# A change to a kernel

A Trainium2 kernel in raw Bass. Each change is traced through the code before it is run; then its result is given, and at the end why.

## The inputs

From the reference program:

~~~python
D_MODEL = 1024
BATCH = 1
SEQ = 256
DEPTH = 2
N_A = DEPTH // 2
N_B = DEPTH - N_A
HEAD_DIM = 64
CHUNK = 128
N_SG = 12
SG_WIDTH = N_SG * HEAD_DIM
DIL_PAIRS = ((128, 1), (512, 4), (2048, 16))
HEADS_PER_DIL = 4
N_DIL_HEADS = HEADS_PER_DIL * len(DIL_PAIRS)
DIL_Q_WIDTH = N_DIL_HEADS * HEAD_DIM
DIL_OUT_WIDTH = HEADS_PER_DIL * HEAD_DIM
N_MEM = 256
MEM_HEADS = 4
MEM_WIDTH = MEM_HEADS * HEAD_DIM
N_EXPERTS = 16
N_EXPERT_GROUPS = 4
EXPERTS_PER_GROUP = N_EXPERTS // N_EXPERT_GROUPS
TOP_K = 2
D_EXPERT = 1024
MOE_BLOCK = 128
ALPHA = (2 * DEPTH) ** 0.25
BETA = (8 * DEPTH) ** -0.25
LN_EPS = 1e-5
ATT_SCALE = 1.0 / math.sqrt(HEAD_DIM)
RET_HEADS = 8
RET_DK = 64
RET_DV = 128
RET_CHUNK = 128
RET_THETA = 10000.0
DSA_HEADS = 8
DSA_DIM = 64
ROT_DIM = DSA_DIM // 4
ROPE_THETA = 500000.0
IDX_HEADS = 4
IDX_DIM = 64
TOPK_MAX = 256
Q_BLOCK = 128
RWKV_HEADS = 8
RWKV_DIM = 64
DECAY_LORA = 64
AAA_LORA = 64
GATE_LORA = 128
RWKV_GN_EPS = 64e-5
D_FF = 2816
RMS_EPS = 1e-6
def setup_inputs(seed=0):
    out = dict(first_inputs(seed))
    for name, value in second_inputs(seed + 1).items():
        if name != "x":
            out[name + "_2"] = value
    return out
def setup_inputs(seed=0):
    import zlib
    import numpy as np
    out = dict(_drawn_inputs(seed))
    spreads = {}
    factors = {'sg_ln_g': 7.659,
     'sg_ln_b': 3.231,
     'norm_ffa_2': 2.7,
     'rwkv_w2_2': 8.0,
     'rwkv_a0_2': 2.848,
     'rwkv_k_k_2': 26.378,
     'rwkv_k_a_2': 5.21,
     'rwkv_ln_w_2': 16.819,
     'rwkv_ln_b_2': 23.986,
     'norm_ffb_2': 4.198,
     'norm_final_2': 22.842}
    for name, (base, spread) in spreads.items():
        noise = np.random.default_rng([zlib.crc32(name.encode()), seed]).standard_normal(out[name].shape)
        drawn = base * np.exp(spread * noise) if base else spread * noise
        out[name] = __import__('jax').numpy.asarray(drawn.astype(out[name].dtype))
    for name, factor in factors.items():
        out[name] = (out[name] * factor).astype(out[name].dtype)
    return out
~~~

## The kernel

This version passes the check below. Parts that the changes do not touch are left out, as marked.

~~~python
from contextlib import ExitStack
import math
import numpy as np
import concourse.bass as bass
from concourse import mybir
F32 = mybir.dt.float32
F32R = mybir.dt.float32r
I32 = mybir.dt.int32
ALU = mybir.AluOpType
ACT = mybir.ActivationFunctionType
AX = mybir.AxisListType
P = 128
D = 1024
KC = D // P
# ... lines 15 to 36 left out
LN_EPS, RMS_EPS, GN_EPS = 1e-5, 1e-6, 64e-5
SCALE = 1.0 / math.sqrt(HD)
NEG = -1e30
PAD_LOW = -3e38
MARK = 3e38
DECAY = math.exp(-0.5)
# ... lines 43 to 49 stand in the diff
DQ, DKV, DKI = 3072, 3584, 3840
RW = 4036
GATE = 5828
RW_CHUNKS = 14
PV_ROWS = {"rwkv_mu": 14, "rwkv_a0": 4, "rwkv_k_k": 4, "rwkv_k_a": 4, "rwkv_r_k": 4,
# ... lines 55 to 60 left out
PV_STEP = P // LAYERS
TURN = {
    "moe0": {
# ... lines 64 to 66 left out
        ("g", "jobs"): 48, ("g", "pieces"): 24, ("g", "half"): 18,
        ("sp", "jobs"): 48,
    },
    "moe1": {
# ... lines 71 to 73 left out
        ("g", "jobs"): 48, ("g", "pieces"): 24, ("g", "half"): 18,
# ... lines 75 to 77 left out
def constants():
# ... lines 79 to 81 left out
    one = {}
    one["ident"] = np.eye(P, dtype=f)
    one["before"] = (s < t).astype(f)
    one["ones"] = np.ones((P, P), f)
    one["zeros"] = np.zeros((P, P), f)
    one["iota"] = np.broadcast_to(np.arange(CAP, dtype=f), (P, CAP))
    one["causal_qp"] = (s <= t).astype(f)
    q = (i[:, None, None] + P * np.arange(T)[None, :, None])
    k = np.arange(SEQ)[None, None, :]
    one["reldist"] = (k - q).astype(f).reshape(P, -1)
    for d in DILATIONS:
        ok = (k <= q) & ((q - k) % d == 0) & ((q - k) // d <= DIL_WINDOW)
        one[f"dil{d}"] = np.where(ok, 0.0, NEG).astype(f).reshape(P, -1)
    two = {}
    two["ident"] = one["ident"]
# ... lines 97 to 104 left out
    while m < CH:
        lv.append(((sc // (2 * m) == tc // (2 * m)) & (sc % (2 * m) < m) & (tc % (2 * m) >= m)).astype(f))
# ... lines 107 to 123 left out
    for part in (one, two):
        at, n, cols = {}, 0, []
        for name, v in part.items():
            at[name] = (n, n + v.shape[1])
            n += v.shape[1]
            cols.append(np.ascontiguousarray(v, f))
        out.append((at, np.ascontiguousarray(np.concatenate(cols, 1))))
    return out
class Counter:
    def __init__(self, semaphore, step=1, start=0):
        self.semaphore, self.step, self.n, self.base = semaphore, step, start, 0
    def value(self, n):
        v = n * self.step
        return v if isinstance(self.base, int) and self.base == 0 else self.base + v
# ... lines 138 to 142 left out
class Ring:
# ... lines 144 to 149 left out
    def value(self, turn, step=1):
        v = turn * step
        return v if isinstance(self.rounds, int) and self.rounds == 0 else self.rounds * step + v
def build(nc, a, out, regions=("A", "moe0", "B", "moe1", "two"), layers_two=LAYERS):
    (c1_at, _), (c2_at, _) = constants()
    NC = max(max(v[1] for v in c1_at.values()), max(v[1] for v in c2_at.values()))
    with ExitStack() as ctx:
# ... lines 157 to 160 left out
        def sb_twice(name, shape):
# ... lines 162 to 164 left out
            return x, nc.alloc_sbuf_tensor_at(name + "_parts", shape, F32R, offset=at)
        ring, ring_parts = sb_twice("weight_ring", [P, SLOTS, 2048])
        X = sb("x_tok", [P, T, D])
        XT, XH = sb_twice("x_chan", [P, KC, SEQ])
        H, H_parts = sb_twice("h_tok", [P, T, D])
        GB = sb("norm_gain_bias", [P, 2, D])
        C = sb("tables", [P, NC + 512])
# ... lines 172 to 174 left out
        def view(at, *shape, of=W):
            size = int(np.prod(shape))
            assert at + size <= ARENA, (at, shape)
            v = of[:, at:at + size]
            if len(shape) == 2:
                v = v.rearrange("p (a b) -> p a b", b=shape[1])
            elif len(shape) == 3:
                v = v.rearrange("p (a b c) -> p a b c", b=shape[1], c=shape[2])
            elif len(shape) == 4:
                v = v.rearrange("p (a b c d) -> p a b c d", b=shape[1], c=shape[2], d=shape[3])
            return v
        class Layout:
            def __init__(self, at=0):
                self.at = at
            def __call__(self, *shape, of=W):
                v = view(self.at, *shape, of=of)
                self.at += int(np.prod(shape))
                return v
        def tab(at, name, *shape):
            lo, hi = at[name]
            v = C[:, lo:hi]
# ... lines 196 to 198 left out
        ident = tab(c1_at, "ident")
# ... lines 200 to 206 left out
        RING_OF = {"A": RAW, "moe0": EXPERT_SLOTS, "B": RAW, "moe1": EXPERT_SLOTS, "two": RAW}
        SEMS = {r: stage_semaphores("_" + r, slots) for r, slots in RING_OF.items()}
        s_full, s_free, s_slot, s_acc_full, s_acc_free, s_used, s_v2p, s_a2p, s_v2a, s_a2v = SEMS["A"]
        def use(semaphores):
            nonlocal s_full, s_free, s_slot, s_acc_full, s_acc_free, s_used, s_v2p, s_a2p, s_v2a, s_a2v
            s_full, s_free, s_slot, s_acc_full, s_acc_free, s_used, s_v2p, s_a2p, s_v2a, s_a2v = semaphores
# ... lines 213 to 219 left out
        s_exp = sem("sparse_exponentials")
# ... lines 221 to 224 left out
        s_spare = [sem(f"spare_rows_loaded{i}") for i in range(SPARES)]
        s_load = {n: sem(f"loaded_{n}") for n in
                  ("norms", "x", "mem", "tables1", "tables2", "ident", "sgw", "router", "brouter", "gb", "rows", "lora", "w0")}
        s_out = sem("stored")
        block = ctx.enter_context(nc.Block())
        class Engine:
# ... lines 231 to 271 left out
            def leave(self, turns):
                steps = TURN[self.tag]
                for k, v in self.all():
# ... lines 275 to 283 left out
                    else:
                        v.base = self.fold(turns, per * v.step, self.old[k]) if per else self.old[k]
            def fold(self, turns, per, old):
                if isinstance(turns, int) and isinstance(old, int):
# ... lines 288 to 293 left out
            def high(self, in_h=False):
# ... lines 295 to 297 left out
                before = self.in_high.get(buf)
                self.in_high[buf] = self.jobs.n
                return buf, before
            def skip(self, k=1):
                self.pieces.n += k
            def take(self):
                return self.pieces.take()[0]
            def filled(self):
                return self.pieces.value((self.pieces.n - 1) // BANKS + 1)
# ... lines 307 to 310 left out
        class Tensor(Engine):
# ... lines 312 to 320 left out
            def transposes(self, blocks):
                b = self.take()
                self.e.wait_ge(s_free[b], self.emptied())
                for lo, src, rows, cols in blocks:
                    last = nc.tensor.transpose(ps[0:cols, b, lo:lo + rows], src, ident[0:rows, 0:rows])
                last.then_inc(s_full[b], 1)
                return b
            def to_channels(self, src, n_chunks, first=0):
                for c in range(first, n_chunks, 2):
                    self.transposes([(j * SEQ + t * P, src[:, t, (c + j) * P:(c + j + 1) * P], P, P)
                                     for j in range(min(2, n_chunks - c)) for t in range(T)])
            def gemm_tok(self, act, kc=KC, n=BLK, col=0, width=None, slot=None, first_inc=None):
                if slot is None:
                    slot = self.job()
                    self.e.wait_ge(s_slot[slot], self.landed())
# ... lines 336 to 338 left out
                w = ring[:, slot, :kc * width].rearrange("p (k n) -> p k n", n=width)
# ... lines 340 to 346 left out
                return slot
            def gemm_chan(self, act, ready=None):
                slot = self.job()
                self.e.wait_ge(s_slot[slot], self.landed())
                b = self.take()
                self.e.wait_ge(s_free[b], self.emptied())
                w = ring[:, slot, :].rearrange("p (k n) -> p k n", n=BLK)
# ... lines 354 to 360 left out
        class Stream(Engine):
            before = None
            def stage(self, name):
                if name != "A":
                    self.before = (s_used, self.jobs)
                super().stage(name)
            def wait_slot(self, held=()):
                if self.jobs.n > self.jobs.size:
                    self.e.wait_ge(s_used, self.in_use())
                elif held:
# ... lines 371 to 375 left out
                    self.e.wait_ge(used, n if isinstance(r, int) and r == 0 else r * old.size + n)
            def load(self, src, n, width):
                s, r = self.jobs.take()
                self.wait_slot(() if self.before is None else (s,))
                self.e.dma_start(ring[:, s, :n * width].rearrange("p (k n) -> p k n", n=width),
                                 src.rearrange("(k p) n -> p k n", p=P)).then_inc(s_slot[s], 16)
            def in_use(self):
                n = self.jobs.n
                r = self.jobs.rounds
                return n if isinstance(r, int) and r == 0 else r * self.jobs.size + n
            def blocks(self, w, lo, hi):
                for c in range(lo, hi, BLK):
                    self.load(w[:, c:min(c + BLK, hi)], KC, min(BLK, hi - c))
            def empty(self, jobs):
                for _ in range(jobs):
                    s, r = self.jobs.take()
                    self.e.wait_ge(s_used, self.in_use())
                    self.e.sem_inc(s_slot[s], 16)
            def pad(self):
                self.empty(-self.jobs.n % self.jobs.size)
        class Relay(Engine):
            def freed(self, jobs=1, pieces=1):
# ... lines 398 to 401 left out
                self.e.sem_inc(s_used, jobs)
            def pad(self):
# ... lines 404 to 406 left out
                if k:
# ... lines 408 to 410 left out
                    self.e.sem_inc(s_used, k)
# ... lines 412 to 428 left out
        def tiny(*shape):
            size = int(np.prod(shape))
            lo = tiny_at[0]
            tiny_at[0] += size
            assert tiny_at[0] <= 1152
            r = small[:, lo:lo + size]
# ... lines 435 to 445 left out
        CAT, CAT_H = view(lay.at, KC, SEQ), lay(KC, SEQ, of=W_parts)
        CAT_L, X_L, MEM_H, MEM_L = (view(lo, KC, SEQ, of=W_parts) for lo in (3584, 5632, 0, 7680))
# ... lines 448 to 452 left out
        lay = Layout(after_mem)
        XG, PM, PG, PGT = lay(KC, P), lay(T, P), lay(T, P), lay(SEQ)
        work = lay.at
        SILU, HG, HT, YD = lay(2, 2 * BLK), lay(D), lay(KC, P), lay(D)
        EXPERT_ROWS = [ring[:, i, :].rearrange("p (k n) -> p k n", n=D) for i in range(SLOTS)] + \
# ... lines 458 to 465 stand in the diff
        SGB = tiny(N_SG)
        NORMS = (("ln1_g", 0), ("ln1_b", 0), ("ln1_g", 1), ("ln1_b", 1), ("ln2_g", 0), ("ln2_b", 0))
        NORM_COLS = tiny(len(NORMS) * KC)
        NORM_ROWS = sb("norm_rows", [len(NORMS) * KC, P])
        TOP2, LOW2, BEST = tiny(T * GROUPS, 2), tiny(T * GROUPS, 2), tiny(T * GROUPS)
# ... lines 471 to 481 left out
        ones_t = tab(c1_at, "ones")
        BUF = {"scores": SBUFF, "ptr": PTR}
        B_X_L, B_CAT_L = view(0, KC, SEQ, of=W_parts), view(11776, 4, SEQ, of=W_parts)
        DIL_P = view(5632, 4, T, SEQ)
        DIL_BIAS = [view(lo, T, SEQ) for lo in (2560, 3072, *range(7680, 9728, 512), *range(18432, 21504, 512))]
        DIL_RATES = view(7680, 3, 2 * SEQ)
# ... lines 488 to 495 left out
        pe, v, s, g, sp = (Tensor(nc.tensor, "pe"), Lanes(nc.vector, "v"), Lanes(nc.scalar, "s"),
                           Relay(nc.gpsimd, "g"), Stream(nc.sync, "sp"))
# ... lines 498 to 500 left out
        def copy_channels(en, mine, dst, n_chunks, gain=None, bias=None):
            for i, c in enumerate(range(0, n_chunks, 2)):
                if i % 2 != mine:
                    en.skip()
                    continue
# ... lines 506 to 508 left out
                for j in range(m):
                    src, o = ps[:, b, j * SEQ:(j + 1) * SEQ], dst[:, c + j, :]
                    if gain is not None:
                        if mine:
                            last = nc.vector.tensor_scalar(o, src, gain[:, c + j:c + j + 1], bias[:, c + j:c + j + 1],
                                                           ALU.mult, ALU.add)
                        else:
                            last = nc.scalar.activation(o, src, ACT.Identity, scale=gain[:, c + j:c + j + 1],
                                                        bias=bias[:, c + j:c + j + 1])
                    elif mine:
                        last = nc.vector.tensor_copy(o, src)
                    else:
                        last = nc.scalar.activation(o, src, ACT.Copy)
                last.then_inc(s_free[b], 1)
        def pe_turn_tokens(src=H, ready=None):
            entry = pe.pieces.n
            banks = [pe.take() for _ in range(KC // 2)]
            for t in range(T):
                pe.e.wait_ge(ready or s_v2p, pe.c["x" if ready else "v2p"].next())
                for i, b in enumerate(banks):
                    if t == 0:
                        pe.e.wait_ge(s_free[b], pe.pieces.value((entry + i) // BANKS + 1))
                    for j in range(2):
                        c = 2 * i + j
                        last = nc.tensor.transpose(ps[:, b, j * SEQ + t * P:j * SEQ + (t + 1) * P],
                                                   src[:, t, c * P:(c + 1) * P], ident)
# ... lines 535 to 550 left out
        def v_scores(heads, probs, bias=None, settle=True):
            for h in heads:
                b = v.take()
                v.e.wait_ge(s_full[b], v.filled())
                if bias is None:
# ... lines 556 to 558 left out
                    continue
# ... lines 560 to 568 left out
            if bias is not None:
# ... lines 570 to 599 left out
        def pe_values(heads, probs, val, out_head, first, final, bank0=4):
            if first:
# ... lines 602 to 604 left out
            for h in heads:
                total[out_head(h)] = total.get(out_head(h), 0) + 1
            def values(h, i, n):
# ... lines 608 to 610 left out
                for jt in range(T):
                    last = pe.mm(at, val(h, jt), BUF["ptr"][:, i % 2, jt, :], start=(jt == 0 and o not in done_in),
                                 stop=(jt == T - 1 and done_in.get(o, 0) == total[o] - 1))
                done_in[o] = done_in.get(o, 0) + 1
                return last
            held = None
            for i, h in enumerate(heads):
# ... lines 618 to 626 left out
        def s_values(heads):
            for i, h in enumerate(heads):
# ... lines 629 to 678 left out
        def s_load_gb(gain, bias, n, wait=True):
            if wait:
                s.e.wait_ge(s_v2a, s.c["v2a"].next())
            for j, x in enumerate((gain, bias) if bias is not None else (gain,)):
                s.e.dma_start(GB[:, j, 0:n], x.partition_broadcast(P)).then_inc(s_load["gb"], 16)
# ... lines 684 to 721 left out
        left = {}
        def v_left(t):
            b, full, count, free = left[t]
            v.e.wait_ge(full, count)
# ... lines 726 to 730 left out
        def v_add_experts(l, between=None):
            for t in range(T):
                v.e.wait_ge(SEMS[f"moe{l}"][3], t + 1)
# ... lines 734 to 801 left out
        def s_a():
            s.e.dma_start(C[:, 0:P], a["tables1"][:, 0:P]).then_inc(s_load["ident"], 16)
            s.e.dma_start(H[:, :, :], a["mem"].rearrange("(t p) n -> p t n", p=P)).then_inc(s_load["mem"], 16)
# ... lines 805 to 839 left out
        def v_a():
# ... lines 841 to 874 left out
            v_norm(UG[:, :, SG:2 * SG], SG, LN_EPS, GB[:, 0, 0:SG], GB[:, 1, 0:SG])[-1].then_inc(s_v2p, 1)
# ... lines 876 to 922 left out
        def sp_a():
# ... lines 924 to 927 left out
            sp.e.dma_start(C[:, P:a["tables1"].shape[1]], a["tables1"][:, P:]).then_inc(s_load["tables1"], 16)
# ... lines 929 to 953 left out
        def pe_turned(probs):
            pe.e.wait_ge(s_exp, pe.c["exp"].next())
# ... lines 956 to 1041 left out
        def s_b():
# ... lines 1043 to 1075 left out
            def exponential(h):
# ... lines 1077 to 1080 left out
                last.then_inc(s_exp, 1)
# ... lines 1082 to 1111 left out
        def v_b():
            v.stage("B")
# ... lines 1114 to 1134 left out
            dist = tab(c1_at, "reldist", SEQ)
            def biases(heads):
                for h in heads:
                    nc.vector.scalar_tensor_tensor(DIL_BIAS[h], dist, slopes[h],
                                                   tab(c1_at, f"dil{DILATIONS[h // DIL_OUT]}", SEQ), ALU.mult, ALU.add)
# ... lines 1140 to 1156 left out
            def softmax_head(h):
                b = v.take()
                v.e.wait_ge(s_full[b], v.filled())
                if h >= 2:
                    v.e.wait_ge(s_exp, v.c["exp"].next())
# ... lines 1162 to 1181 left out
            v.e.wait_ge(s_exp, v.c["exp"].next(2))
# ... lines 1183 to 1230 left out
        def g_b():
            g.stage("B")
# ... lines 1233 to 1248 left out
        def sp_b():
            sp.stage("B")
# ... lines 1251 to 1258 left out
            return en.e.snap(more * (PAIRS // 2) + (PAIRS // 2 - 1))
        def later_pair(en, i):
            return i if isinstance(i, int) else en.e.snap(i & (PAIRS - 1))
        def loops(en, l, steps, body):
            with en.e.Fori(0, steps) as i:
# ... lines 1264 to 1269 stand in the diff
            pe.e.wait_ge(s_load["router"], 16)
            pe.e.wait_ge(s_load["tables1"], 16)
            b = pe.take()
            pe.e.wait_ge(s_free[b], pe.emptied())
            for t in range(T):
# ... lines 1275 to 1281 left out
            zeros = tab(c1_at, "zeros")
# ... lines 1283 to 1288 left out
            before = tab(c1_at, "before")
# ... lines 1290 to 1292 left out
            pe.mm(ps[:, b, 32:48], ones_t, E01[:, 0, :], start=True, stop=False)
            pe.mm(ps[:, b, 32:48], ones_t, E01[:, 1, :], start=False, stop=True).then_inc(s_full[b], 1)
            def pair_rows(x, k):
                return x.rearrange("p (j q k) -> p j k q", q=P, k=2)[:, k // 2, k % 2, :]
            def two_pieces():
                opened = [pe.take() for _ in range(2)]
# ... lines 1299 to 1320 stand in the diff
                if j < 3:
                    last.then_inc(s_half, 1)
            def gather(i):
                b = pe.take()
                pe.e.wait_ge(s_free[b], pe.emptied())
                for kk in range(4):
                    for t in range(T):
                        last = pe.mm(ps[:, b, kk * P:(kk + 1) * P], pair_rows(X[:, t, :], i * 4 + kk), PM[:, t, :],
# ... lines 1329 to 1333 left out
            def begin(gathered):
                read(gathered[0])
                gate = two_pieces()
                step(0, gate, XG)
                return gate, gathered[1]
            def rest(begun, first=False):
                gate, second_half = begun
                up = two_pieces()
                step(0, up, XG)
# ... lines 1343 to 1349 stand in the diff
                pe.e.wait_ge(s_v2p, pe.c["v2p"].next())
                gathered = [] if last else [gather(0)]
                turned = []
                for i in range(2):
                    read(up_piece + i)
                    pe.transposes([(jj * P, pair_rows(HG, i * 4 + jj), P, P) for jj in range(4)])
                    turned.append(pe.pieces.n - 1)
                if not last:
                    gathered.append(gather(1))
                for t in range(T):
                    pe.transposes([(0, PG[:, t, :], P, P)])
                for piece in turned:
                    read(piece)
# ... lines 1363 to 1369 stand in the diff
                def scatter(t, half):
                    return pe.mm(ps[:, 4 + 2 * t + half, :], PGT[:, t * P:(t + 1) * P],
                                 YD[:, half * 512:(half + 1) * 512], start=False, stop=last, skip_group_check=True)
                if last:
                    for half in range(2):
                        read(down_piece + half)
                    for t in range(T):
                        scatter(t, 0)
                        scatter(t, 1).then_inc(s_acc_full, 1)
                else:
                    for half in range(2):
                        read(down_piece + half)
                        for t in range(T):
                            scatter(t, half)
                return gate
            pe.e.wait_ge(s_v2p, pe.c["v2p"].next())
            rest(begin([gather(0), gather(1)]), True)
            rest(down(first=True))
            def body(i):
                for _ in range(2):
                    rest(down())
            loops(pe, l, later_pairs(pe), body)
            down(last=True)
        def s_moe(l):
# ... lines 1394 to 1405 left out
            def pair(last):
                s.other_jobs(24)
                for half in range(2):
                    b = s.take()
                    s.e.wait_ge(s_full[b], s.filled())
                    nc.scalar.activation(SILU[:, half, :], ps[:, b, :], ACT.Silu).then_inc(s_free[b], 1)
                s.skip(2)
                if not last:
                    evict(flat(XG[:, 0:4, :]))
                evict(flat(HT[:, 0:4, :]))
                s.skip(1 if last else 2)
                for t in range(T):
                    evict(PGT[:, t * P:(t + 1) * P])
                evict(YD[:, 0:512])
                s.skip()
            evict(flat(XG[:, 0:4, :]))
            s.skip()
            pair(False)
            s_load_gb(a["ln2_g"][l], a["ln2_b"][l], D, wait=False)
            def body(i):
                for _ in range(2):
                    pair(False)
            loops(s, l, later_pairs(s), body)
            pair(True)
        def v_moe(l):
            v.stage(f"moe{l}")
# ... lines 1432 to 1517 left out
            iota = tab(c1_at, "iota")
            def places(pr):
                cols = bass.ds(pr * 2, 2)
# ... lines 1521 to 1539 left out
            def pair(i, last):
# ... lines 1541 to 1548 left out
                for half in range(2):
                    b = v.take()
                    v.e.wait_ge(s_full[b], v.filled())
                    gate = v.pieces.n - 3
                    v.e.wait_ge(s_free[gate % BANKS], v.read_out(gate))
                    nc.vector.tensor_tensor(HG[:, half * 512:(half + 1) * 512], SILU[:, half, :], ps[:, b, :],
                                            ALU.mult).then_inc(s_free[b], 1)
                v.skip(1 if last else 2)
                evict(flat(HT[:, 4:8, :]))
                if not last:
                    evict(flat(XG[:, 4:8, :]))
# ... lines 1560 to 1569 left out
            evict(flat(XG[:, 4:8, :]))
            pair(0, False)
            def body(i):
                for k in range(2):
                    pair(i * 2 + (1 + k), False)
            loops(v, l, later_pairs(v), body)
            pair(PAIRS - 1, True)
# ... lines 1577 to 1592 stand in the diff
                g.freed(2, 2)
                g.freed(2, 2)
# ... lines 1595 to 1601 stand in the diff
                    down()
                    gate_and_up()
            loops(g, l, later_pairs(g), body)
            down(last=True)
        def sp_moe(l):
            sp.stage(f"moe{l}")
            used, old = sp.before
            def rows_of_expert(w, e, j, pr):
                src = a[w][l, bass.ds(pr * 2 + e, 1), j * 2 * P:(j + 1) * 2 * P, :]
                sp.e.lower_val(src.offset * 4)
                return src.rearrange("o (p k) n -> p (o k) n", p=P)
            def one(w, e, j, pr):
                sl, r = sp.jobs.take()
                src = rows_of_expert(w, e, j, pr)
                sp.wait_slot()
                sp.e.dma_start(EXPERT_ROWS[sl], src).then_inc(s_slot[sl], 16)
            def gate_and_up(pr):
                for j in range(4):
                    for w in ("w_gate", "w_up"):
                        for e in range(2):
                            one(w, e, j, pr)
            def down(pr, first=0):
                for j in range(first, 4):
# ... lines 1625 to 1654 stand in the diff
                sp.enter(f"moe{l}", (i, 1))
                for k in range(2):
                    down(later_pair(sp, i * 2 + (1 + k)))
                    gate_and_up(later_pair(sp, i * 2 + (2 + k)))
            sp.leave(steps)
            down(PAIRS - 1)
# ... lines 1661 to 1665 left out
        LORA, G2 = GB[:, 1, 0:512], GB[:, 1, 512:1024]
        W0B = C[:, NC:NC + 512]
# ... lines 1668 to 1671 left out
        AH, AL, XL = (lay(n, SEQ, of=W_parts) for n in (D_FF // P, D_FF // P, KC))
# ... lines 1673 to 1679 left out
        RQKT, RTMP = lay(T, D), lay(4, T, 4, 32)
        RVT, RGT, QKT, STM, RO = lay(T, D), lay(T, D), lay(KC, SEQ), lay(4, 384), lay(T, D)
        YTL = view(8704, KC, SEQ, of=W_parts)
        XLM = lay(KC, SEQ, of=W_parts)
        DT, DTMP, DTV = lay(T, D), lay(4, T, 16, 8), lay(T, HD)
        lay = Layout(branch)
        DCT = lay(KC, SEQ)
        IS, RL, WORKD, MASK = lay(T, SEQ), lay(T, SEQ), lay(T, SEQ), lay(T, SEQ)
        DPRB, DSB, DPTR = lay(DH, T, SEQ), lay(2, T, SEQ), lay(4, T, SEQ)
        TOP8, RCP_TOK = tiny(T, 8), tiny(T, DH)
        RATES = view(branch + KC * SEQ, 2, SEQ)
        lay = Layout()
        WR_, WK_, LR, WA, KKN, LWT, PI, IPI = (lay(4, SEQ), lay(4, SEQ), lay(2, SEQ), lay(4, SEQ), lay(4, SEQ),
                                               lay(T, 512), lay(4, SEQ), lay(4, SEQ))
        MT = view(0, 2 * WH, 4 * CH)
# ... lines 1695 to 1698 left out
        TOK = [lay(T, 512), view(5632, T, 512), view(6656, T, 512)]
# ... lines 1700 to 1704 left out
        YTS, MTMPS = YO, view(7680, T, BLK)
        GATES_S = [view(lo, T, BLK) for lo in (15360, 15872, 4608, 5120)]
        YOH, YOL = view(11264, 4, SEQ, of=W_parts), view(12288, 4, SEQ, of=W_parts)
        GATES_W = view(4096, T, D)
        AM, YM = view(4096, 2 * WH, CH), view(14336, 2 * WH, CH)
        XM = BK[:, 0].rearrange("p a b -> p (a b)").rearrange("p (i n) -> p i n", n=CH)
        lo = 8192 + (1 + 1 + 1 + 2 + 2 + 3) * 1024
        XTM = view(lo, 2 * WH, CH)
        def pv(name, n=None):
            lo = PV_AT[name]
            return PV[:, lo:lo + PV_ROWS[name]]
        def v_rms(between=None):
            for t in range(T):
# ... lines 1718 to 1720 left out
                nc.vector.tensor_scalar(H[:, t, :], X[:, t, :], RSTD[:, t:t + 1], None, ALU.mult).then_inc(s_v2p, 1)
                if t == 0 and between is not None:
                    between()
        def s_rate(t):
            s.e.wait_ge(s_x, s.c["x"].next())
            nc.scalar.activation(H[:, t, :], X[:, t, :], ACT.Square, accum_out=SS[:, t:t + 1])
            s.sync()
            nc.scalar.activation(RSTD[:, t:t + 1], SS[:, t:t + 1], ACT.Sqrt, bias=EPS[:, :],
                                 scale=1.0 / D).then_inc(s_root_known, 1)
# ... lines 1730 to 1734 left out
        def s_part_high(in_h=False):
# ... lines 1736 to 1738 left out
            if before:
                s.e.wait_ge(s_used, RAW + before)
# ... lines 1741 to 1752 left out
        def s_ahead(*loads):
            for m in loads:
                s_part_high()
                s.other_jobs(whole_after.get(m, 0))
        def v_ahead(*loads):
            for m in loads:
                v_part_low()
                v.other_jobs(whole_after.get(m, 0))
# ... lines 1761 to 1764 left out
        def pe_tok(act, entry=None, first_inc=None, late=None):
# ... lines 1766 to 1768 left out
            for t in range(T):
                for k in range(KC):
                    if entry is not None and t == 0:
                        chunk_ready(entry, k)
                    if late is not None and t == 0 and k == KC - 2:
# ... lines 1774 to 1787 left out
        def pe_chan(act, entry=None):
# ... lines 1789 to 1791 left out
            for j in range(2):
                for k in range(KC):
                    if entry is not None and j == 0:
# ... lines 1795 to 1798 left out
        def s_high(dst, gain, n_chunks=KC, first=0):
            for c in range(first, n_chunks, 2):
                b = s.take()
                s.e.wait_ge(s_full[b], s.filled())
                for j in range(2):
                    last = nc.scalar.activation(dst[:, c + j, :], ps[:, b, j * SEQ:(j + 1) * SEQ], ACT.Copy,
                                                scale=1.0 if gain is None else gain[:, c + j:c + j + 1])
                last.then_inc(s_a2v, 1)
        def v_low(dst, high, gain, n_chunks=KC, first=0):
            for c in range(first, n_chunks, 2):
                b = v.take()
                v.e.wait_ge(s_a2v, v.c["a2v"].next())
                for j in range(2):
                    if gain is not None:
# ... lines 1813 to 1815 left out
                if gain is None:
# ... lines 1817 to 1821 left out
        def pe_ffn():
# ... lines 1823 to 1836 left out
            def down(i):
                w = part(D)
                pe.e.wait_ge(s_v2p, pe.c["v2p"].next())
                final = i == FF_STEPS - 1
                for t, j in [(t, j) for t in range(T) for j in range(2)] if final else \
                        [(t, j) for j in range(2) for t in range(T)]:
                    c = 2 * i + j
                    h = [x[:, c, t * P:(t + 1) * P] for x in (AH, AL)]
                    for half in range(2):
                        last = products(ps[:, 4 + 2 * t + half, :], h,
                                        [x[:, j, half * 512:(half + 1) * 512] for x in w],
                                        c == 0, c == D_FF // P - 1)
                    if final and j == 1:
                        last.then_inc(s_acc_full, 1)
                if not final:
                    last.then_inc(s_aj, 1)
# ... lines 1853 to 1899 left out
        def v_ffn(gain, ahead=None):
# ... lines 1901 to 1903 left out
            for i in range(FF_STEPS):
# ... lines 1905 to 1926 left out
                hi, lo = AH[:, 2 * i:2 * i + 2, :], AL[:, 2 * i:2 * i + 2, :]
                nc.vector.tensor_copy(hi, FTMP[:, :, :])
                v.sync()
                nc.vector.tensor_tensor(lo, FTMP[:, :, :], f32(hi), ALU.subtract).then_inc(s_v2p, 1)
# ... lines 1931 to 1939 left out
        def g_ffn():
            g.skip(4)
            for i in range(FF_STEPS):
                g.freed(2, 2 if i else 3)
                if i:
                    g.e.wait_ge(s_aj, g.c["aj"].next())
                    g.jobs.n += 1
                    g.e.sem_inc(s_used, 1)
            g.e.wait_ge(s_acc_full, g.c["acc"].next(T))
            g.jobs.n += 1
            g.e.sem_inc(s_used, 1)
# ... lines 1951 to 1966 left out
        def s_load_rows():
            at = 0
            for name, n in PV_ROWS.items():
                for l in range(LAYERS):
                    lo = l * PV_STEP + at
                    s.e.dma_start(ROWS[lo:lo + n, :], a[name + "_2"][l:l + 1, :].rearrange("o (c p) -> (o c) p", p=P))\
                        .then_inc(s_load["rows"], 16)
                at += n
        def pe_params():
            pe.e.wait_ge(s_load["rows"], 16 * LAYERS * len(PV_ROWS))
# ... lines 1977 to 2003 left out
        def v_merge_retention(n):
# ... lines 2005 to 2008 left out
            nc.vector.tensor_tensor(H[:, :, gate_cols(n)], GATEB[:, n % 2], heads2(b), ALU.mult).then_inc(s_free[b], 1)
# ... lines 2010 to 2014 left out
        def pe_merge_sparse(n):
            pe_tok((XH, XLM))
            sparse_slot[0] = pe.gemm_tok(YTS, kc=4, col=(n % 2) * BLK, width=2 * BLK,
                                         slot=sparse_slot[0] if n % 2 else None)
# ... lines 2019 to 2062 left out
        def v_merge_rwkv():
            v.e.wait_ge(s_a2v, v.c["a2v"].next())
            v.e.sem_inc(s_acc_free, 1)
# ... lines 2066 to 2072 left out
        def g_merge_rwkv():
            for _ in range(4):
                g.e.wait_ge(s_gates, g.c["gates"].next())
                g.jobs.n += 1
                g.e.sem_inc(s_used, 1)
# ... lines 2078 to 2271 left out
        def s_sparse():
# ... lines 2273 to 2277 left out
            def exponential(h):
# ... lines 2279 to 2282 left out
                last.then_inc(s_exp, 1)
# ... lines 2284 to 2295 left out
        def v_sparse():
# ... lines 2297 to 2313 left out
            src = IS
            for i in range(TOPK // 8):
# ... lines 2316 to 2321 left out
                src = WORKD
# ... lines 2323 to 2331 left out
            def softmax_head(h):
                b = v.take()
                v.e.wait_ge(s_full[b], v.filled())
                if h >= 2:
                    v.e.wait_ge(s_exp, v.c["exp"].next())
# ... lines 2337 to 2353 left out
            v.e.wait_ge(s_exp, v.c["exp"].next(2))
# ... lines 2355 to 2375 left out
        def pe_headsum(src, n_chunks=4):
            pe.e.wait_ge(s_v2p, pe.c["v2p"].next())
            for c in range(0, n_chunks, 2):
                b = pe.take()
                pe.e.wait_ge(s_free[b], pe.emptied())
                pe.mm(ps[:, b, :], head_sum, flat(src[:, c:c + 2, :]), start=True, stop=True).then_inc(s_full[b], 1)
# ... lines 2382 to 2401 left out
        def v_rates_of_tokens(first, second, op1, op2):
            b = v.take()
            v.e.wait_ge(s_full[b], v.filled())
            nc.vector.tensor_scalar(flat(RSS[:, :, :]), ps[:, b, 0:T * RH], first, second, op1, op2).then_inc(s_free[b], 1)
# ... lines 2406 to 2690 left out
        def v_rwkv():
# ... lines 2692 to 2728 left out
            for c in range(0, 4, 2):
                b = v.take()
                v.e.wait_ge(s_full[b], v.filled())
                kk = flat(KKN[:, c:c + 2])
                nc.vector.tensor_tensor(kk, kk, ps[:, b, :], ALU.mult).then_inc(s_free[b], 1)
# ... lines 2734 to 2901 left out
        def s_two():
# ... lines 2903 to 2905 left out
            for l in range(layers_two):
# ... lines 2907 to 2909 left out
                if l == 0:
                    s.e.dma_start(C[:, P:a["tables2"].shape[1]], a["tables2"][:, P:]).then_inc(s_load["tables2"], 16)
                    s.e.dma_start(GB[:, 0, :], a["norm_final_2"].partition_broadcast(P)).then_inc(s_load["gb"], 16)
# ... lines 2913 to 3016 left out
        def _(e):
            for stage in RING_OF:
                use(SEMS[stage])
                for b in range(BANKS):
                    e.sem_inc(s_free[b], 1)
                e.sem_inc(s_acc_free, 1)
# ... lines 3023 to 3030 left out
        def _(e):
            for stage, slots in RING_OF.items():
                use(SEMS[stage])
                e.sem_inc(s_used, slots)
# ... lines 3035 to 3054 left out
    (_, tables1), (_, tables2) = constants()
# ... lines 3056 to 3073 left out
~~~

## The check

Each version is built for the chip and then run in the instruction-level simulator with its race detector on. The run must end, and the outputs must be finite and agree with the reference within bounds. A version can fail by a data race, a semaphore race, a deadlock, NaN or inf, wrong values, a read of memory that it has not written, or a refusal by the build. The simulator fills memory that was never written with NaN and refuses most reads of bytes that still belong to an earlier tile.

## Change 1, to the kernel above

~~~diff
--- before.py
+++ after.py
@@ -43,7 +43,7 @@
 SLOTS = 8
 RAW, HIGHS = 5, 3
 EXPERT_SLOTS = 16
-SPARES = 4
+SPARES = 6
 BANKS = 4
 BLK = 256
 RQ, RK, RV, RG = 0, 512, 1024, 2048
@@ -458,8 +458,15 @@
             [view(at, 2, D) for at in (13568, 15616, 17664, 19712, 0, 8960, 11008)] + \
             [XT.rearrange("p c n -> p (c n)").rearrange("p (k n) -> p k n", n=D)]
         table_end = max(hi for _, hi in c1_at.values())
-        SPARE_ROWS = [view(work, 2, D), view(work + 2 * D, 2, D),
-                      C[:, table_end:table_end + 2 * D].rearrange("p (k n) -> p k n", n=D), GB[:, :, :]]
+        def column_halves(x):
+            return [x[:, :, half * 512:(half + 1) * 512] for half in range(2)]
+        def of_table(lo):
+            return column_halves(C[:, lo:lo + 2 * D].rearrange("p (k n) -> p k n", n=D))
+        h_rows = column_halves(H[:, :, :])
+        SPARE_ROWS = [column_halves(view(work, 2, D)), column_halves(view(work + 2 * D, 2, D)),
+                      of_table(table_end), column_halves(GB[:, :, :]),
+                      [h_rows[1], view(work + 4 * D, 2, 512)], of_table(c1_at["causal_qp"][0])]
+        SPARE_ROWS_BY_LAYER = [SPARE_ROWS, SPARE_ROWS[:4] + [h_rows] + SPARE_ROWS[5:]]
         LSUM, MX, NMX, RCP = (tiny(DIL_HEADS, T) for _ in range(4))
         ST, MVAR, RSTD = tiny(T, 12, 6)[:, :, 0:4, :], tiny(T, 2), tiny(T)
         EPS, LNEPS, READY = tiny(1), tiny(1), tiny(1)
@@ -1264,6 +1271,10 @@
                 en.enter(f"moe{l}", (i, 1))
                 body(i)
             en.leave(steps)
+        def down_spares(l, j):
+            return {2: (None if l == 0 else 5, 4), 3: (2, 3)}.get(j, (None, None))
+        def spare_loaded(l, i):
+            return {4: (32, 48)[l], 5: 16}.get(i, 16 * (l + 1))
         def pe_moe(l):
             pe.stage(f"moe{l}")
             entry = pe_turn_tokens(X)
@@ -1299,22 +1310,22 @@
                 for b in opened:
                     pe.e.wait_ge(s_free[b], pe.emptied())
                 return opened
-            def step(j, opened, act, spare=None):
+            def step(j, opened, act, spares=(None, None)):
                 rows = []
-                for e in range(2):
+                for spare in spares:
                     if spare is None:
                         slot = pe.job()
                         pe.e.wait_ge(s_slot[slot], pe.landed())
-                        rows.append(EXPERT_ROWS[slot])
+                        rows.append(column_halves(EXPERT_ROWS[slot]))
                     else:
-                        pe.e.wait_ge(s_spare[spare + e], 16 * (l + 1))
-                        rows.append(SPARE_ROWS[spare + e])
+                        pe.e.wait_ge(s_spare[spare], spare_loaded(l, spare))
+                        rows.append(SPARE_ROWS_BY_LAYER[l][spare])
                 for kk in range(2):
                     for half in range(2):
                         for e in range(2):
                             last = pe.mm(ps[e * CAP:(e + 1) * CAP, opened[half], :],
                                          act[:, 2 * j + kk, e * CAP:(e + 1) * CAP],
-                                         rows[e][:, kk, half * 512:(half + 1) * 512],
+                                         rows[e][half][:, kk, :],
                                          start=(j == 0 and kk == 0), stop=(j == 3 and kk == 1))
                         if j == 3 and kk == 1:
                             last.then_inc(s_full[opened[half]], 1)
@@ -1343,7 +1354,7 @@
                 for j in range(1, 4):
                     if j == 2:
                         read(second_half)
-                    step(j, gate, XG, 0 if first and j == 3 else None)
+                    step(j, gate, XG, (0, 1) if first and j == 3 else (None, None))
                     step(j, up, XG)
             def down(last=False, first=False):
                 up_piece = pe.pieces.n - 2
@@ -1363,7 +1374,7 @@
                 opened = two_pieces()
                 down_piece = pe.pieces.n - 2
                 for j in range(4):
-                    step(j, opened, HT, 2 if first and j == 0 else None)
+                    step(j, opened, HT, down_spares(l, j) if first else (None, None))
                 gate = None if last else begin(gathered)
                 for t in range(T):
                     read(down_piece - 2 + t)
@@ -1577,16 +1588,15 @@
         def g_moe(l):
             g.stage(f"moe{l}")
             g.skip(6 + 2)
-            def steps_done(n, spare=0):
-                for i in range(n):
+            def steps_done(n, ring_jobs=2):
+                for _ in range(n):
                     g.e.wait_ge(s_half, g.c["half"].next())
-                    if i < spare:
-                        continue
-                    g.jobs.n += 2
-                    g.e.sem_inc(s_used, 2)
-            def down(last=False, spare=0):
+                    g.jobs.n += ring_jobs
+                    if ring_jobs:
+                        g.e.sem_inc(s_used, ring_jobs)
+            def down(last=False):
                 g.skip(4 if last else 6)
-                steps_done(3, spare)
+                steps_done(3)
                 g.freed(2, 2)
             def gate_and_up():
                 steps_done(6)
@@ -1595,7 +1605,10 @@
             steps_done(6)
             g.skip(2)
             g.freed(2, 2)
-            down(spare=1)
+            g.skip(6)
+            steps_done(2)
+            steps_done(1, down_spares(l, 2).count(None))
+            g.skip(2)
             gate_and_up()
             def body(i):
                 for _ in range(2):
@@ -1625,30 +1638,48 @@
                     for e in range(2):
                         one("w_down", e, j, pr)
             def spare(i, w, e, j):
-                sp.e.dma_start(SPARE_ROWS[i], rows_of_expert(w, e, j, 0)).then_inc(s_spare[i], 16)
+                left, right = SPARE_ROWS_BY_LAYER[l][i]
+                whole = bass.AP(left.tensor, left.offset, [left.ap[0], left.ap[1], [1, D]])
+                sp.e.dma_start(whole, rows_of_expert(w, e, j, 0)).then_inc(s_spare[i], 16)
+            def spare_half(i, half, w, e, j):
+                src = rows_of_expert(w, e, j, 0)[:, :, half * 512:(half + 1) * 512]
+                sp.e.dma_start(SPARE_ROWS_BY_LAYER[l][i][half], src).then_inc(s_spare[i], 16)
             turn = [(w, e, j) for j in range(3) for w in ("w_gate", "w_up") for e in range(2)] + \
-                [("w_up", e, 3) for e in range(2)] + [("w_down", e, 1) for e in range(2)]
+                [("w_up", e, 3) for e in range(2)] + [("w_down", e, 0) for e in range(2)]
             for _ in turn:
                 sp.jobs.take()
             def first_turn(sl):
                 sp.e.dma_start(EXPERT_ROWS[sl], rows_of_expert(*turn[sl], 0)).then_inc(s_slot[sl], 16)
-            spare(2, "w_down", 0, 0)
+            spare(2, "w_down", 0, 3)
+            if l == 0:
+                spare_half(4, 0, "w_down", 1, 2)
+            else:
+                sp.e.wait_ge(s_exp, 1)
+                spare(5, "w_down", 0, 2)
             sp.e.wait_ge(s_room, l + 1)
             for sl in range(SLOTS, SLOTS + 4):
                 first_turn(sl)
+            if l == 1:
+                sp.e.wait_ge(SEMS["B"][3], 2)
+                spare(4, "w_down", 1, 2)
             for sl in range(SLOTS):
                 sp.wait_slot((sl,))
                 first_turn(sl)
             sp.e.wait_ge(used, old.size + old.n)
             spare(0, "w_gate", 0, 3)
             spare(1, "w_gate", 1, 3)
+            if l == 0:
+                spare_half(4, 1, "w_down", 1, 2)
             for sl in range(SLOTS + 4, EXPERT_SLOTS - 1):
                 first_turn(sl)
             sp.e.wait_ge(s_gained, l + 1)
-            spare(3, "w_down", 1, 0)
+            spare(3, "w_down", 1, 3)
             sp.e.wait_ge(s_routed, l + 1)
             first_turn(EXPERT_SLOTS - 1)
-            down(0, 2)
+            for j in (1, 2):
+                for e, i in enumerate(down_spares(l, j)):
+                    if i is None:
+                        one("w_down", e, j, 0)
             gate_and_up(1)
             steps = later_pairs(sp)
             with sp.e.Fori(0, steps) as i:
~~~

### Trace

1. Hunks in order.
- `SPARES = 6`: two more `s_spare` semaphores.
- `SPARE_ROWS` becomes pairs of 512-column halves. Spare 4 is `H[:, :, 512:]` plus `view(work + 4 * D, 2, 512)` in layer 0 and all of `H` in layer 1. Spare 5 lies in `C` from `causal_qp`.
- `down_spares` and `spare_loaded` are new.
- `step` takes a pair of spares. Spares 0 and 1 keep gate j=3; down j=3 takes spares 2 and 3; down j=2 takes (None, 4) or (5, 4).
- `g_moe` changes its first down accounting.
- `sp_moe` gets a new `turn`, new spare loads and half loads, and waits on `s_exp` and `SEMS["B"][3]`.

2. Do the ring jobs match? `turn` has 12 + 2 + 2 = 16 entries. PE consumes gate/up j=0..2 as jobs 0-11, gate j=3 from spares, up j=3 as 12 and 13, and down j=0 as 14 and 15. Then sp issues j=1 (jobs 16, 17) and j=2: one job (e=0) for l=0, none for l=1. Totals are 19 and 18. PE takes the same, because both read `down_spares`. Loop turns carry 48 jobs, three rounds of 16, so an odd entry position stays static. The streams match.

3. Does g agree? `steps_done(6)` gives 12 jobs and `g.freed(2, 2)` makes 14. `steps_done(2)` gives 18, and `steps_done(1, down_spares(l, 2).count(None))` gives 19 or 18. Half increments in a down are j=0, 1, 2, three in all, and 2 + 1 = 3 waits. Pieces: skip(6) then skip(2) equals the old skip(6) plus freed's two. The zero case emits no `sem_inc`. This agrees.

4. Spare semaphore values. Spare 4 gets 16 + 16 = 32 in layer 0, then 48 in layer 1. `(32, 48)[l]` asks for the full sum of both halves, so partial counts of the two in-flight DMAs cannot satisfy it. Spare 5 gets 16 once, only in layer 1. Spares 0 to 3 get 16 and 32. Contents: spare 2 holds e=0 j=3, spare 3 holds e=1 j=3, spare 4 holds e=1 j=2 and spare 5 holds e=0 j=2, as `step` uses them.

5. The `whole` pattern. `left.ap` is [row, 128], [1024, 2], [1, 512]; replacing the last by [1, 1024] gives two full rows in the same partition, inside the tensor. Spare 4 in layer 1 is `H` with the same strides. The half source slice is 512 contiguous columns, and its destination has the same [128, 2, 512] shape. Partition comes from dim 0 alone. These operands are legal.

6. Spare 5's range. From `causal_qp` the tables run 128 + 4 * 512 = 2176 columns, so 2048 columns stay below `table_end` and miss `ident`, `before`, `ones`, `zeros` and `iota`. Are `reldist` and `dil*` still read by `biases` after the first `s_exp`? The calls of `biases` are left out, so this stays undecided.

7. Spare 4's bytes. For l=0 the load of `H[:, :, 512:]` has no wait of its own after sp_a; the uses of `H` in region A are left out. For l=1 it waits for `SEMS["B"][3]` at 2. The right half in layer 0 sits directly after YD (work + 4096 on), behind `sp.e.wait_ge(used, old.size + old.n)`. Whether another view uses it is left out.

8. Who next writes each spare after its moved read? Spares 2 and 3 were read at down j=0 and are now read at j=3, the last step of that down. Spare 3 is `GB[:, :, :]`. In `s_moe`, after the first `pair(False)`, comes `s_load_gb(a["ln2_g"][l], a["ln2_b"][l], D, wait=False)`. It starts DMAs into `GB[:, 0, 0:D]` and `GB[:, 1, 0:D]` and skips the `s_v2a` wait. What orders it behind PE's reads?

9. Scalar's last wait in that pair belongs to `evict(YD[:, 0:512])`, down piece 0, followed by `s.skip()` for piece 1. The body of `evict` is left out, but its piece is half 0 by the skip order. PE's `step` at j=3, kk=1 runs half 0 e=0, e=1 with `last.then_inc(s_full[opened[0]], 1)`, and only then half 1 e=0, e=1 with the increment of `s_full[opened[1]]`. The half 1, e=1 matmul reads `rows[1][1][:, 1, :]`, which is `GB[:, 1, 512:1024]`.

10. So piece 0's increment fires before PE's last read of GB. Scalar evicts YD's first half and issues the GB loads; nothing printed makes it wait for piece 1, which is the vector engine's. In the old code the GB reads were at j=0, ahead of the half 0 increment in PE's program order, and the Trainium skill's TensorE page says matmuls complete in program order, so the same wait covered them. Now the bias DMA into `GB[:, 1, :]` and the half 1 matmuls have no semaphore path between them. PE's following work (`begin`, the scatter) feeds no wait ahead of this DMA.

11. Could timing hide it? The DMA needs about half a microsecond or more to deliver, so the values might still be right. The race detector asks for an order, and half 1's completion would give one. This holds in both layers.

12. The tables2 load on the scalar queue falls in a later stage, after the whole expert region; spares 2 and 5 are read in the first down, so it adds no nearer hazard from the printed lines.

13. Weighing: the counts, semaphore values and shapes close. The open places (`H` in layer 0, the arena behind YD, the tables behind `s_exp`) rest on unseen lines and would also be races if wrong. The GB reload against PE's half 1 read in the first down of moe0 is unordered by the printed lines, so a data race is the forecast.

Verdict before the run: it fails with a data race (chance of passing: 10 in 100).

### Result

The version failed with a data race.

~~~text
RaceCondition: Single-core race (core 0)
WRITE(norm_gain_bias) without proper synchronization with prior op READ(norm_gain_bias) which is PE instruction #1001, but this WRITE is only synchronized with PE instructions through #999. The current op is SDMA packets on HWDGE queue of Activation (qActDynamicHW) engines 0,1,2,3,4,5,6,7,8,9,10,11,12,13,14,15 (#28 on engine 0).
Prior Instruction I-1204 :  PE Matmult out=[dt.float32@psum_set+263680:[[4096, 64], [1, 512]]] in=[dt.float32@norm_gain_bias_set+1536:[[2048, 128], [1, 512]], dt.float32@arena_set+6848:[[21760, 128], [1, 64]]] start_tensor_calc=False stop_tensor_calc=True tile_size=(128, 64) tile_position=(0, 64)  update:S[piece_full3_moe0]++1
Current Instruction I-20020 : ACT DMACopy out=[dt.float32@norm_gain_bias_set+1024:[[2048, 128], [1, 1024]]] in=[dt.float32@in_ln2_b_set:[[0, 128], [1, 1024]]] queue=qActDynamicHW mode=Copy oob_is_err=True cce_op=AluOpType.bypass single_packet=False ant_dge_precooked=True  update:S[loaded_gb]+=16
~~~

## Trying a fix

Steps 8 to 10 found this fault. I-20020 is the bias DMA from `s_load_gb` into `GB[:, 1, :]`, synchronized through PE #999, the half 0 increment; I-1204, #1001, is the half 1, e=1 matmul reading `GB[:, 1, 512:1024]`. Its own update of `piece_full3_moe0` supplies the missing order.

~~~diff
--- before.py
+++ after.py
@@ -1433,4 +1433,5 @@
             s.skip()
             pair(False)
+            s.e.wait_ge(s_full[(s.pieces.n - 1) % BANKS], s.filled())
             s_load_gb(a["ln2_g"][l], a["ln2_b"][l], D, wait=False)
             def body(i):
~~~

After the first pair, `s.skip()` leaves `s.pieces.n` at 20, so the wait names bank 3 and `filled()` gives 5: down piece 1, whose increment sits on I-1204. Later increments of that bank come from PE after the counted one, so the wait is safe. PE needs nothing that Scalar does afterwards, so no deadlock cycle appears. Both layers are covered. The unseen uses of `H`, of the arena behind YD and of the tables behind `s_exp`, remain the risk of a second race. Chance of passing: 70 in 100.

The patched version passed the check.

The pass confirms that the one wait closes the fault, and reports no other race; the patched version was not run on a chip. It cures, giving up the GB loads' overlap with the half 1 matmuls. "PE needs nothing that Scalar does afterwards" is false: later banks need Scalar's `then_inc(s_free[b], 1)`; the awaited increment does not.

## Why change 1 failed

The rule comes from the message: a write must be ordered after the last read of its bytes, and here the wait for an earlier piece does not give that order. Before the change, program order protected the load, since the GB reads at down j=0 came ahead of the half 0 increment. On a chip nothing orders the pair, yet about 0.6 µs of DMA latency may let the read finish first (not run).

The trace in hindsight. Steps 8 to 10 decided it, and they hold: buffer, bias DMA, matmul and missing wait are as the message has them. Recounted: 16 entries in `turn`, 19 and 18 jobs, `s_spare` at 32 and 48, 2176 table columns. Step 11's claim for both layers follows from the shared code; the message shows only moe0. Steps 6 and 7 left doubts on left-out lines (`biases` against spare 5, `H` and the arena behind YD). The patched version keeps those bytes and waits and passed, so the check found no race there. Step 9 inferred the piece of `evict`, whose body is left out, from the skips; the message agrees.

To carry over. When an operand's last read moves to a later step of a multi-piece matmul group, recheck every later writer of that buffer: a wait on the first piece's completion does not cover matmuls issued after that increment, and a skipped piece gives its engine no wait.
